# A change to a kernel

A Trainium2 kernel in raw Bass. Each change is traced through the code before it is run; then its result is given, and at the end why.

## The inputs

From the reference program:

~~~python
D_MODEL = 1024
BATCH = 1
SEQ = 512
DEPTH = 2
DEC_BATCH = 8
DEC_SEQ = 1
PAST_LEN = 1024
PAGE_SIZE = 128
N_A_LAYERS = DEPTH // 2
N_B_LAYERS = DEPTH - N_A_LAYERS
RET_HEADS = 4
RET_DK = D_MODEL // RET_HEADS
RET_DV = 2 * RET_DK
RET_CHUNK = 128
ROPE_BASE = 10000.0
DIFF_HEADS = 8
DIFF_DH = D_MODEL // (2 * DIFF_HEADS)
DIFF_W = DIFF_HEADS * 2 * DIFF_DH
Q_BLOCK = 128
REL_BUCKETS = 32
REL_MAX_DIST = 128
FFN_DIM = 2816
LN_EPS = 1e-5
DEEPNORM_ALPHA = (2.0 * DEPTH) ** 0.25
DEEPNORM_BETA = (8.0 * DEPTH) ** -0.25
kernel_name = "yoco_retention_diffattn_decoder_step"
_drawn_inputs = setup_inputs
def setup_inputs(seed: int = 0) -> dict:
    key = jax.random.key(seed)
    ks = jax.random.split(key, 20)
    f32 = jnp.float32
    n_pages = PAST_LEN // PAGE_SIZE
    n_used = DEC_BATCH * n_pages
    n_pool = n_used + n_used // 4
    def nrm(k, shape, scale):
        return jax.random.normal(k, shape, f32) * scale
    perm = jax.random.permutation(ks[5], n_pool)[:n_used]
    return {
        "x_prompt": nrm(ks[0], (BATCH, SEQ, D_MODEL), 1.0),
        "x_sample": nrm(ks[1], (DEC_BATCH, DEC_SEQ, D_MODEL), 1.0),
        "state_ret": nrm(ks[2], (N_A_LAYERS, DEC_BATCH, RET_HEADS, RET_DK, RET_DV), 0.5),
        "cache_k": nrm(ks[3], (n_pool, PAGE_SIZE, DIFF_HEADS, 2 * DIFF_DH), 1.0),
        "cache_v": nrm(ks[4], (n_pool, PAGE_SIZE, DIFF_HEADS, 2 * DIFF_DH), 1.0),
        "page_table": perm.reshape(DEC_BATCH, n_pages).astype(jnp.int32),
        "ln_g": 1.0 + nrm(ks[6], (DEPTH, 3, D_MODEL), 0.02),
        "ln_b": nrm(ks[7], (DEPTH, 3, D_MODEL), 0.02),
        "ffn_w_in": nrm(ks[8], (DEPTH, 2, D_MODEL, 2 * FFN_DIM), D_MODEL ** -0.5),
        "ffn_w_out": nrm(ks[9], (DEPTH, 2, FFN_DIM, D_MODEL), DEEPNORM_BETA * FFN_DIM ** -0.5),
        "ret_w_in": nrm(ks[10], (N_A_LAYERS, D_MODEL, 2 * RET_HEADS * RET_DK + 2 * RET_HEADS * RET_DV), D_MODEL ** -0.5),
        "ret_w_out": nrm(ks[11], (N_A_LAYERS, RET_HEADS * RET_DV, D_MODEL), DEEPNORM_BETA * (RET_HEADS * RET_DV) ** -0.5),
        "w_kv": nrm(ks[12], (D_MODEL, 2 * DIFF_W), D_MODEL ** -0.5),
        "diff_w_q": nrm(ks[13], (N_B_LAYERS, D_MODEL, DIFF_W), D_MODEL ** -0.5),
        "diff_w_o": nrm(ks[14], (N_B_LAYERS, DIFF_W, D_MODEL), DEEPNORM_BETA * DIFF_W ** -0.5),
        "diff_lambda": nrm(ks[15], (N_B_LAYERS, 4, DIFF_DH), 0.1),
        "diff_subln_g": 1.0 + nrm(ks[16], (N_B_LAYERS, 2 * DIFF_DH), 0.02),
        "rel_bias": nrm(ks[17], (REL_BUCKETS, DIFF_HEADS), 0.5),
    }
def setup_inputs(seed=0):
    import zlib
    import numpy as np
    out = dict(_drawn_inputs(seed))
    spreads = {}
    factors = {'diff_subln_g': 65.531}
    for name, (base, spread) in spreads.items():
        noise = np.random.default_rng([zlib.crc32(name.encode()), seed]).standard_normal(out[name].shape)
        drawn = base * np.exp(spread * noise) if base else spread * noise
        out[name] = __import__('jax').numpy.asarray(drawn.astype(out[name].dtype))
    for name, factor in factors.items():
        out[name] = (out[name] * factor).astype(out[name].dtype)
    return out
~~~

## The kernel

This version passes the check below. Parts that the changes do not touch are left out, as marked.

~~~python
import math
from contextlib import ExitStack
import numpy as np
import concourse.bass as bass
from concourse import mybir
F32 = mybir.dt.float32
F32R = mybir.dt.float32r
I32 = mybir.dt.int32
ACT = mybir.ActivationFunctionType
ALU = mybir.AluOpType
AX = mybir.AxisListType
P = 128
D = 1024
SEQ = 512
DEC = 8
T = SEQ + DEC
HALF = T // 2
KT = D // P
FFN = 2816
FT = FFN // P
DEPTH = 2
PAST = 1024
PAGE = 128
NPG = PAST // PAGE
RH = 4
DK = D // RH
DV = 2 * DK
DH = 64
NH = 8
TB = SEQ // P
# ... lines 31 to 35 left out
UC = 256
UK = 8
# ... lines 38 to 41 left out
UB, UNITS = {}, 0
for _name, _nu in STAGES:
    UB[_name] = UNITS
    UNITS += _nu
def trunk_kernel(nc, x_t, w_in, w_out, w_ret_in, w_ret_out, w_q, w_kv, w_o, ln_g, ln_b, state,
# ... lines 47 to 50 left out
    with ctx:
        base = [(nc.sbuf_base + 31) // 32 * 32]
        def at(name, shape, dt, off):
            return nc.alloc_sbuf_tensor_at(name, shape, dt, offset=off)
# ... lines 55 to 60 left out
        def sem(name):
            return ctx.enter_context(nc.semaphore(name))
        WR = new("WR", [P, 2, UK, UC])
        WH = new("WH", [P, 2, UK, UC], F32R)
        WL = new("WL", [P, 2, UK, UC], F32R)
        XH = new("XH", [P, KT, T], F32R)
        XL = new("XL", [P, KT, T], F32R)
        off_hh = base[0]
        HH = new("HH", [P, FT, T], F32R)
        off_hl = base[0]
        HL = new("HL", [P, FT, T], F32R)
        off_x = base[0]
        X = new("X", [P, KT, T])
        off_ft = base[0]
        SG = new("SG", [P, 2, T])
        HF = new("HF", [P, 2, T])
        IDN = new("IDN", [P, P])
        ONES = new("ONES", [P, P])
        LNG = new("LNG", [P, 6, KT])
        LNB = new("LNB", [P, 6, KT])
        COL = new("COL", [P, 16])
        BD = new("BD", [P, NPG, NH, 2])
        BN = new("BN", [P, NH, 2])
        PTAB = new("PTAB", [1, DEC * NPG], I32)
        off_sp = base[0]
        EPS_LN, EPS_1, SUBG, NLAM, LAMW = (COL[:, i:i + 1] for i in range(5))
# ... lines 87 to 106 left out
        RQ = at("RQ", [P, 2, T], F32, off_x)
        RK = at("RK", [P, 2, T], F32, off_x + 4160)
        RT = at("RT", [P, T], F32, off_x + 8320)
        PT = at("PT", [P, 1280], F32, off_x + 10400)
        COS = at("COS", [P, T], F32, off_sp)
        SIN = at("SIN", [P, T], F32, off_sp + 2080)
        SPR = at("SPR", [P, 2, DV], F32, off_sp + 4160)
        V8 = at("V8", [DEC, DV], F32, off_sp + 8256)
        RX = at("RX", [P, 2, T], F32, off_ft)
# ... lines 116 to 131 stand in the diff
        VN = at("VN", [P, NH, DEC], F32, off_sp + 4608)
        ST = at("ST", [P, 16], F32, off_sp + 4864)
        V8D = at("V8D", [DEC, D], F32, off_sp + 4928)
        VS = at("VS", [P, 2, T], F32, off_ft)
        small = [at(f"DS{i}", [P, P], F32, off_ft + 512 * i) for i in range(8)]
        M1, DG, PRD, SN, MB, SUMS, RC, WN = small
        WD = at("WD", [P, DEC, NPG, NH], F32, off_ft + 4160)
        end = max(off_sp + 8256 + DV * 4, off_sp + 4928 + D * 4)
        assert end <= nc.sbuf_usable_end, end - nc.sbuf_usable_end
        PS = ctx.enter_context(nc.psum_tensor("PS", [P, 8, 512], F32))
# ... lines 142 to 144 left out
        half_done = sem("half_done")
        gate_ready = [sem("gate_ready0"), sem("gate_ready1")]
        h_ready = [sem("h_ready0"), sem("h_ready1")]
        hh_ready = sem("hh_ready")
        hl_ready = sem("hl_ready")
# ... lines 150 to 160 left out
        xl_ready = sem("xl_ready")
# ... lines 162 to 174 left out
        g_ready = [sem("g_ready0"), sem("g_ready1")]
# ... lines 176 to 207 left out
        og_lo = sem("og_lo")
# ... lines 209 to 219 left out
        v_out = sem("v_out")
        head_copied = sem("head_copied")
        strip_loaded = [sem("strip_loaded0"), sem("strip_loaded1")]
        sc_done = sem("sc_done")
        ss_ready = sem("ss_ready")
        mx_ready = sem("mx_ready")
        ex_ready = sem("ex_ready")
        rc_ready = sem("rc_ready")
        s0n_ready = sem("s0n_ready")
        ww_ready = sem("ww_ready")
        wtr_done = sem("wtr_done")
        wt_ready = sem("wt_ready")
        pv_done = sem("pv_done")
        of_ready = sem("of_ready")
        pt_loaded = sem("pt_loaded")
        page_loaded = [sem(f"page_loaded{i}") for i in range(4)]
        page_used = [sem(f"page_used{i}") for i in range(4)]
        sca_ready = sem("sca_ready")
# ... lines 238 to 248 left out
        soft_step = sem("soft_step")
        res_done = [sem("res_done0"), sem("res_done1")]
        acc_zero = sem("acc_zero")
        dof_ready = sem("dof_ready")
# ... lines 253 to 259 stand in the diff
        on_lo = sem("on_lo")
        y_out = sem("y_out")
        block = ctx.enter_context(nc.Block())
        def halves(ap):
            return ap.rearrange("p (h c) -> p h c", h=2)
        def tile_ps(c):
# ... lines 266 to 271 stand in the diff
            def load(src, u, r, nk):
                sp.wait_ge(lo_ready, u * 2 + r)
                sp.dma_start(WR[:, r, 0:nk, :], src).then_inc(raw_loaded[r], 16)
            def ffn_loads(n):
                u_in, u_out = UB[f"in{n}"] // 2, UB[f"out{n}"] // 2
                with sp.Fori(0, 11) as i:
                    for r in range(2):
                        load(w_in[bass.ds(i * 2 + (22 * n + r), 1)].rearrange("a p k c -> (a p) k c"),
                             i + u_in, r, UK)
                with sp.Fori(0, 2) as i:
                    for j in range(6):
                        k0 = UK * (j % 3)
                        nk = min(UK, FT - k0)
# ... lines 285 to 326 left out
        def _(pool):
# ... lines 328 to 339 left out
            def strip(h):
                return (bias_rep[bass.ds(h, 1), P - 1:P - 1 + P * (LINE - 1)]
                        .rearrange("a (p c) -> (a p) c", p=P)[:, 0:SEQ])
# ... lines 343 to 376 left out
            pool.wait_ge(half_done, 2 * UB["q"])
            pool.memset(QB[:, :, :, :], 0.0).then_inc(qb_zero, 1)
            for i in range(4):
                pool.wait_ge(k_ready[0], i + 1)
                pool.wait_ge(k_ready[1], i + 1)
                pool.dma_start(k_t[:, bass.ds(i * 2, 2), :], KTT[:, bass.ds(i * 2, 2), :]).then_inc(k_out, 16)
            pool.wait_ge(dvt_ready, 8 * TB // 2)
            for j in range(TB):
                pool.dma_start(v_p[j], VTOK[:, j, :]).then_inc(v_out, 16)
            pool.wait_ge(v8d_ready, 8)
# ... lines 387 to 405 stand in the diff
                pool.wait_ge(strip_loaded[r], 16 * (NH // 2))
                pool.wait_ge(s_out[r], 16 * RH * 4)
            pool.wait_ge(spr_out, 16 * RH)
            pool.wait_ge(k_out, 16 * 4)
            pool.wait_ge(v_out, 16 * (TB + 1))
            pool.wait_ge(v8_out, 16 * RH)
# ... lines 412 to 419 stand in the diff
                    for k in range(nk):
                        for w, a, n in ((WH, xh, 0), (WH, xl, 1), (WL, xh, 2)):
                            for h in range(2):
                                mm = pe.matmul(PS[:, 2 * c + h, 0:HALF], w[:, r, k, c * P:c * P + P],
                                               a[:, k0 + k, h * HALF:(h + 1) * HALF],
                                               start=(first and k == 0 and n == 0),
                                               stop=(last and k == nk - 1 and n == 2))
                    mm.then_inc(half_done, 1)
            def plain(stage, n, ready, base):
                with pe.Fori(0, n // 2) as i:
# ... lines 430 to 445 stand in the diff
                    mm = pe.matmul(PS[:, 4 + h, 0:HALF], ONES[:, :], ACC[:, h * HALF:(h + 1) * HALF],
                                   start=True, stop=True)
                mm.then_inc(mean_ready, 1)
                for d in range(KT):
                    pe.wait_ge(sq_ready, KT * n + d + 1)
                    for h in range(2):
                        mm = pe.matmul(PS[:, 6 + h, 0:HALF], ONES[:, :], SQ[:, d % 2, h * HALF:(h + 1) * HALF],
                                       start=(d == 0), stop=(d == KT - 1))
# ... lines 454 to 465 left out
            pe.wait_ge(xl_ready, KT * 2)
            with pe.Fori(0, RH) as h:
                for j in range(6):
                    free = ((g_ready, 0), (rope_in, 1), (rope_in, 2), (v_ready, 1), (v_ready, 2), (g_ready, 1))[j]
# ... lines 470 to 518 left out
                for g in range(2):
                    mm = pe.matmul(PS[:, 4 + g, 0:HALF], ONES[:, :], RA[:, 1, g * HALF:(g + 1) * HALF],
# ... lines 521 to 523 left out
                pe.wait_ge(ro_ready, h * 4 + 4)
                for e in range(4):
                    pe.wait_ge(rn_sq, h * 4 + e + 1)
                    for g in range(2):
# ... lines 528 to 537 stand in the diff
            ffn(2, 3)
            layer_norm(3)
            pe.wait_ge(xl_ready, KT * 5)
            plain("q", 4, q_ready, 0)
# ... lines 542 to 546 left out
            with pe.Fori(0, 2) as i:
                for r in range(2):
                    unit(i * 2 + (UB["kv"] + 4 + r), r, UK, 0, XH, XL, True, True, (vs_ready, i * 2 + r))
                    for c in range(2):
                        pe.wait_ge(vs_ready[c], i * 2 + (r + 1))
                        pe.wait_ge(dvt_ready, i * 8 + 4 * r + 2 * c)
                        for jb in range(TB):
                            mm = pe.transpose(PS[:, 4 + jb // 2, (jb % 2) * P:(jb % 2 + 1) * P],
                                              VS[:, c, jb * P:(jb + 1) * P], IDN[:, :])
                            if jb % 2:
                                mm.then_inc(dvt_done, 1)
                        pe.wait_ge(v8d_ready, i * 4 + 2 * r + c)
# ... lines 559 to 634 stand in the diff
        @block.scalar
        def _(act):
            def ahead(half_u, r, first=False):
                act.wait_ge(raw_loaded[r], half_u * 16 + 16)
                if not first:
                    act.wait_ge(half_done, half_u * 4 + (2 * r - 2))
                act.activation(WH[:, r, :, :], WR[:, r, :, :], ACT.Copy).then_inc(hi_ready, 1)
            def ffn(n):
                u0 = UB[f"in{n}"] // 2
                with act.Fori(0, 11) as i:
                    for c in range(2):
                        act.wait_ge(half_done, i * 4 + (4 * u0 + c + 1))
                        act.wait_ge(h_ready[c], i + 11 * n)
                        act.activation(halves(SG[:, c, :]), tile_ps(c), ACT.Silu).then_inc(gate_ready[c], 1)
                    ahead(i + (u0 + 1), 0)
                    for c in range(2):
                        act.wait_ge(h_ready[c], i + (11 * n + 1))
                        act.activation(HH[:, bass.ds(i * 2 + c, 1), :].rearrange("p a c -> p (a c)"),
                                       HF[:, c, :], ACT.Copy).then_inc(hh_ready, 1)
# ... lines 654 to 689 left out
            with act.Fori(0, RH) as h:
                for j in range(6):
                    for c in range(2):
                        act.wait_ge(half_done, h * 12 + (4 * ub + 2 * j + c + 1))
                        if j < 2:
                            act.wait_ge(rope_step, h * 12 + 6 * j)
                            act.wait_ge(rn_sqm, h * 4)
                            a = act.activation(halves(RX[:, c, :]), tile_ps(c), ACT.Copy,
                                               scale=1.0 if j == 0 else DK ** -0.5)
# ... lines 699 to 729 left out
                for b in range(DEC):
                    for t in range(2):
                        act.wait_ge(sn_ready, h * 16 + max(0, 2 * b + t - 1))
                        act.activation(TMP[:, t, :], VBC[:, b, :], ACT.Copy,
                                       scale=RK[:, t, SEQ + b:SEQ + b + 1]).then_inc(kv_ready, 1)
# ... lines 735 to 761 left out
            with act.Fori(0, 2) as i:
                for r in range(2):
                    for c in range(2):
                        act.wait_ge(half_done, i * 4 + (4 * uq + 2 * r + c + 1))
# ... lines 766 to 769 left out
            with act.Fori(0, 2) as i:
                for r in range(2):
                    for c in range(2):
                        act.wait_ge(half_done, i * 4 + (4 * uk + 2 * r + c + 1))
# ... lines 774 to 777 left out
            with act.Fori(0, 2) as i:
                for r in range(2):
                    for c in range(2):
                        act.wait_ge(half_done, i * 4 + (4 * uk + 8 + 2 * r + c + 1))
                        kept = i * 4 if r == 0 else i * 4 + (c + 1)
                        act.wait_ge(v8d_done, kept)
                        act.wait_ge(vn_ready, kept)
# ... lines 785 to 826 stand in the diff
                    ahead(i + (u0 + 1), r)
            layer_norm(4)
            ffn(3)
            layer_norm(5)
        @block.vector
        def _(dve):
# ... lines 833 to 837 left out
            def residual(d, pair, c, half, ln, scale, parts=False):
                x = X[:, bass.ds(d, 1), :].rearrange("p a (h c) -> p (a h) c", h=2)
                xf = X[:, bass.ds(d, 1), :].rearrange("p a c -> p (a c)")
                dve.wait_ge(half_done, half)
                if not parts:
                    dve.scalar_tensor_tensor(x, tile_ps(c), scale, x, ALU.mult, ALU.add).then_inc(res_done[c], 1)
                    dve.wait_ge(res_done[c], pair + (4 * ln + 1))
                else:
                    hi = XH[:, bass.ds(d, 1), :].bitcast(F32).rearrange("p a (h c) -> p (a h) c", h=2)
                    lo = XL[:, bass.ds(d, 1), :].bitcast(F32).rearrange("p a c -> p (a c)")
                    dve.scalar_tensor_tensor(x, tile_ps(c), scale, hi, ALU.mult, ALU.add).then_inc(res_done[c], 1)
                    dve.wait_ge(res_done[c], pair + (4 * ln + 1))
                    dve.tensor_tensor(xf, xf, lo, ALU.add).then_inc(y_ready, 1)
                    dve.wait_ge(y_ready, d + (KT * (ln // 4) + 1))
                dve.wait_ge(acc_ready, d + KT * ln)
                dve.tensor_tensor(ACC[:, :], ACC[:, :], xf, ALU.add).then_inc(acc_ready, 1)
            def clear_acc(ln):
                dve.memset(ACC[:, :], 0.0).then_inc(acc_zero, 1)
                dve.wait_ge(acc_zero, ln + 1)
# ... lines 857 to 872 left out
            def ffn(n):
# ... lines 874 to 888 left out
                ln = (0, 2, 3, 5)[n]
# ... lines 890 to 995 left out
            dve.wait_ge(spr_out, 16 * RH)
# ... lines 997 to 1007 left out
            for m in range(2):
                dve.tensor_copy(QB[m * DH:(m + 1) * DH, :, :, m],
                                QT[m * DH:(m + 1) * DH, :, SEQ:T].rearrange("p h b -> p b h")).then_inc(qb_ready, 1)
# ... lines 1011 to 1013 left out
            with dve.Fori(0, 2) as i:
                for r in range(2):
                    for c in range(2):
                        n = 2 * r + c
                        dve.wait_ge(vs_ready[c], i * 2 + (r + 1))
                        dve.tensor_copy(VN[:, bass.ds(i * 4 + n, 1), :].rearrange("p a c -> p (a c)"),
                                        VS[:, c, SEQ:T]).then_inc(vn_ready, 1)
                        for g in range(2):
                            dve.wait_ge(dvt_done, i * 8 + (2 * n + g + 1))
                            dve.tensor_copy(VTOK[:, 2 * g:2 * g + 2, bass.ds(i * 512 + n * P, P)],
                                            PS[:, 4 + g, 0:2 * P].rearrange("p (j e) -> p j e", j=2)
                                            ).then_inc(dvt_ready, 1)
# ... lines 1026 to 1061 stand in the diff
            dve.wait_ge(sca_ready, DEC)
            dve.tensor_reduce(M1[:, :].rearrange("p (b m) -> p b m", b=DEC), SCA[:, :, :, :].rearrange("p b g m -> p b m g"),
                              AX.X, ALU.max).then_inc(pagemax_ready, 1)
            dve.tensor_tensor(PRD[:, 0:DEC * NH].rearrange("p (b h) -> p b h", b=DEC),
                              QT[:, :, SEQ:T].rearrange("p h b -> p b h"), KTT[:, :, SEQ:T].rearrange("p h b -> p b h"),
                              ALU.mult).then_inc(newprod_ready, 1)
            dve.wait_ge(pagemax_turned, 1)
            dve.tensor_reduce(MC, PS[:, 4, 0:P], AX.X, ALU.max).then_inc(soft_step, 1)
            step(1)
            dve.tensor_scalar(DG[:, :], IDN[:, :], MC, None, ALU.mult).then_inc(maxdiag_ready, 1)
            dve.wait_ge(newscore_done, 1)
            sn = SN[:, :].rearrange("p (b h m) -> p b h m", b=DEC, m=2)
            for m in range(2):
                dve.scalar_tensor_tensor(sn[:, :, :, m], PS[:, (6, 2)[m], 0:DEC * NH].rearrange("p (b h) -> p b h", b=DEC),
                                         DH ** -0.5, BN[:, :, m].unsqueeze(1).to_broadcast([P, DEC, NH]),
                                         ALU.mult, ALU.add).then_inc(soft_step, 1)
# ... lines 1078 to 1083 left out
            dve.tensor_tensor(SCA[:, :, :, :], SCA[:, :, :, :], over_pages(MB), ALU.subtract).then_inc(shifted, 1)
            dve.tensor_tensor(SN[:, :], SN[:, :], MB[:, :], ALU.subtract).then_inc(shifted, 1)
            dve.wait_ge(dec_exp, 2)
            dve.tensor_reduce(SUMS[:, :].rearrange("p (b m) -> p b m", b=DEC),
                              SCA[:, :, :, :].rearrange("p b g m -> p b m g"), AX.X, ALU.add).then_inc(pagesum_ready, 1)
            dve.wait_ge(sum_spread, 1)
            dve.tensor_tensor(RC[:, :], PS[:, 7, 0:P], SN[:, :], ALU.add).then_inc(soft_step, 1)
            step(5)
            dve.reciprocal(RC[:, :], RC[:, :]).then_inc(soft_step, 1)
            step(6)
            rc1 = RC[:, :].rearrange("p (x m) -> p x m", m=2)[:, :, 1]
            dve.tensor_scalar(rc1, rc1, NLAM, None, ALU.mult).then_inc(soft_step, 1)
            step(7)
            dve.tensor_tensor(SCA[:, :, :, :], SCA[:, :, :, :], over_pages(RC), ALU.mult).then_inc(soft_step, 1)
            dve.tensor_tensor(SN[:, :], SN[:, :], RC[:, :], ALU.mult).then_inc(soft_step, 1)
            step(9)
            sca = SCA[:, :, :, :].rearrange("p b g (h m) -> p (b g h) m", m=2)
            dve.tensor_tensor(WD[:, :, :, :].rearrange("p b g h -> p (b g h)"), sca[:, :, 0], sca[:, :, 1], ALU.add
# ... lines 1102 to 1112 stand in the diff
                              ).then_inc(new_step, 1)
# ... lines 1114 to 1126 stand in the diff
                for r in range(2):
                    for c in range(2):
                        residual(i * 4 + (2 * r + c), i * 2 + r, c, i * 4 + (4 * u0 + 2 * r + c + 1), 4,
                                 1.0 / ALPHA, True)
# ... lines 1131 to 1163 left out
def kernel(x_prompt, x_sample, state_ret, cache_k, cache_v, page_table, ln_g, ln_b, ffn_w_in, ffn_w_out,
# ... lines 1165 to 1204 left out
    outs = {"y_t": (P, KT, T), "state_p": (RH, P, 2, DV), "state_s": (DEC, RH, P, 2, DV), "k_t": (P, NH, T),
# ... lines 1206 to 1219 left out
~~~

## The check

Each version is built for the chip and then run in the instruction-level simulator with its race detector on. The run must end, and the outputs must be finite and agree with the reference within bounds. A version can fail by a data race, a semaphore race, a deadlock, NaN or inf, wrong values, a read of memory that it has not written, or a refusal by the build. The simulator fills memory that was never written with NaN and refuses most reads of bytes that still belong to an earlier tile. The race detector takes semaphore waits and drains, with what follows from them, as order. Queue order serves between TensorE's matmuls and transposes, except in the row-tile case below; on another engine it does not order a compute instruction's write after an earlier compute instruction's read, whatever the distance. It also counts as data races, when nothing orders them, two engines on one PSUM bank and 32-partition quadrant, reads included; two matmuls from different row tiles of one tiling mode into one bank and quadrant; and two Pool instructions in which different Q7 cores both read or both write the same 16 partitions, the cores being counted from each operand's start partition. A wait on an engine's compute instruction covers its earlier compute instructions. Most reads of SBUF or PSUM bytes last written under another tensor's name are refused, padding included.

## Change 1, to the kernel above

~~~diff
--- before.py
+++ after.py
@@ -116,16 +116,16 @@
         RA = at("RA", [P, 2, T], F32, off_ft + 4160)
         QT = at("QT", [P, NH, T], F32, off_hh)
         KTT = at("KTT", [P, NH, T], F32, off_hh + 16640)
-        WT = at("WT", [P, TB, SEQ], F32, off_hh + 33280)
+        WT = at("WT", [P, 1280], F32, off_hh + 33280)
         STRIP = at("STRIP", [P, 2, SEQ], F32, off_hh + 41472)
         OF = at("OF", [P, NH, T], F32, off_hl)
         o = off_hl + 16640
         VTOK = at("VTOK", [P, TB, D], F32, o)
-        SS = at("SS", [P, 2, SEQ], F32, o + 16384)
-        WW = at("WW", [P, SEQ], F32, o + 20480)
-        QHD = at("QHD", [P, SEQ], F32, o + 22528)
-        KHD = at("KHD", [P, SEQ], F32, o + 24576)
-        VHD = at("VHD", [P, TB, P], F32, o + 26624)
+        SS = [at("SS0", [P, 2, SEQ], F32, o + 16384), at("SS1", [P, 2, SEQ], F32, off_sp + 4928)]
+        QHD = [at("QHD0", [P, SEQ], F32, o + 22528), at("QHD1", [P, SEQ], F32, off_ft + 6208)]
+        KHD = [at("KHD0", [P, SEQ], F32, o + 20480), at("KHD1", [P, SEQ], F32, off_hh + 38400)]
+        VHD = [at("VHD0", [P, TB, P], F32, o + 26624), at("VHD1", [P, TB, P], F32, o + 24576)]
+        RSN = at("RSN", [P, NH, T], F32, off_hh + 16640)
         PG = at("PG", [P, 4, D], F32, off_x)
         SCA = at("SCA", [P, DEC, NPG, 2 * NH], F32, off_sp)
         QB = at("QB", [P, DEC, NH, 2], F32, off_sp + 4096)
@@ -253,7 +253,7 @@
         new_step = sem("new_step")
         on_sq = sem("on_sq")
         on_mm = sem("on_mm")
-        on_step = sem("on_step")
+        on_ln = sem("on_ln")
         on_rs = sem("on_rs")
         on_mul = sem("on_mul")
         on_hi = sem("on_hi")
@@ -266,6 +266,8 @@
             return PS[:, 2 * c:2 * c + 2, 0:HALF]
         def strip_at(jb):
             return sum(SEQ - P * j for j in range(jb))
+        def turned_at(qb):
+            return P * qb * (qb + 1) // 2
         @block.sync
         def _(sp):
             sp.dma_start(X[:, :, :], x_t).then_inc(x_loaded, 16)
@@ -387,19 +389,16 @@
             pool.dma_start(v_s, V8D[:, :]).then_inc(v_out, 16)
             for r in range(2):
                 pool.dma_start(STRIP[:, r, :], strip(r)).then_inc(strip_loaded[r], 16)
-            def head_pair(i, more):
-                for r in range(2):
-                    pool.wait_ge(pv_done, i * 2 + r)
-                    for dst, src in ((QHD[:, :], QT[:, bass.ds(i * 2 + r, 1), 0:SEQ]),
-                                     (KHD[:, :], KTT[:, bass.ds(i * 2 + r, 1), 0:SEQ])):
-                        pool.tensor_copy(dst, src.rearrange("p a c -> p (a c)")).then_inc(head_copied, 1)
-                    pool.tensor_copy(VHD[:, :, :], VTOK[:, :, bass.ds(i * (2 * P) + r * P, P)]
-                                     ).then_inc(head_copied, 1)
-                    if more:
-                        pool.wait_ge(ss_ready, i * 16 + 8 * (r + 1))
-                        pool.dma_start(STRIP[:, r, :], strip(i * 2 + (r + 2))).then_inc(strip_loaded[r], 16)
-            for i in range(NH // 2):
-                head_pair(i, i < NH // 2 - 1)
+            for h in range(NH):
+                r = h % 2
+                if h >= 2:
+                    pool.wait_ge(pv_done, h - 1)
+                pool.tensor_copy(QHD[r][:, :], QT[:, h, 0:SEQ]).then_inc(head_copied, 1)
+                pool.tensor_copy(KHD[r][:, :], KTT[:, h, 0:SEQ]).then_inc(head_copied, 1)
+                pool.tensor_copy(VHD[r][:, :, :], VTOK[:, :, h * P:(h + 1) * P]).then_inc(head_copied, 1)
+                if 1 <= h < NH - 1:
+                    pool.wait_ge(ss_ready, 8 * h)
+                    pool.dma_start(STRIP[:, 1 - r, :], strip(h + 1)).then_inc(strip_loaded[1 - r], 16)
             pool.wait_ge(x_ready, 6 * KT)
             pool.dma_start(y_t, X[:, :, :]).then_inc(y_out, 16)
             for r in range(2):
@@ -412,8 +411,24 @@
             pool.wait_ge(y_out, 16)
         @block.tensor
         def _(pe):
-            def unit(u, r, nk, k0, xh, xl, first, last, free):
+            def unit(u, r, nk, k0, xh, xl, first, last, free, fresh=None):
                 pe.wait_ge(lo_ready, u + 2)
+                if fresh:
+                    for c in range(2):
+                        if first and free:
+                            pe.wait_ge(free[0][c], free[1])
+                    for k in range(nk):
+                        pe.wait_ge(fresh[0], fresh[1] + k + 1)
+                        for c in range(2):
+                            for w, a, n in ((WH, xh, 0), (WH, xl, 1), (WL, xh, 2)):
+                                for h in range(2):
+                                    mm = pe.matmul(PS[:, 2 * c + h, 0:HALF], w[:, r, k, c * P:c * P + P],
+                                                   a[:, k0 + k, h * HALF:(h + 1) * HALF],
+                                                   start=(first and k == 0 and n == 0),
+                                                   stop=(last and k == nk - 1 and n == 2))
+                            if k == nk - 1:
+                                mm.then_inc(half_done, 1)
+                    return
                 for c in range(2):
                     if first and free:
                         pe.wait_ge(free[0][c], free[1])
@@ -430,16 +445,22 @@
                     for r in range(2):
                         unit(i * 2 + (UB[stage] + r), r, UK, 0, XH, XL, True, True, (ready, i * 2 + (base + r)))
             def ffn(n, ln):
-                pe.wait_ge(xl_ready, KT * (ln + 1))
-                with pe.Fori(0, 11) as i:
-                    unit(i * 2 + UB[f"in{n}"], 0, UK, 0, XH, XL, True, True, (h_ready, i + 11 * n))
+                def pair(i, fresh):
+                    unit(i * 2 + UB[f"in{n}"], 0, UK, 0, XH, XL, True, True,
+                         (h_ready, i + 11 * n) if n or not fresh else None, fresh)
                     unit(i * 2 + (UB[f"in{n}"] + 1), 1, UK, 0, XH, XL, True, True, (gate_ready, i + (11 * n + 1)))
-                pe.wait_ge(hl_ready, FT * (n + 1))
-                with pe.Fori(0, 2) as i:
+                pair(0, (xl_ready, KT * ln))
+                with pe.Fori(1, 11) as i:
+                    pair(i, None)
+                def outs(i, fresh):
                     for j in range(6):
                         k0 = UK * (j % 3)
-                        unit(i * 6 + (UB[f"out{n}"] + j), j % 2, min(UK, FT - k0), k0, HH, HL,
-                             j % 3 == 0, j % 3 == 2, (res_done, i * 2 + (4 * ln + j // 3)))
+                        unit(i * 6 + (UB[f"out{n}"] + j), j % 2, min(UK, FT - k0), k0, HH, HL, j % 3 == 0,
+                             j % 3 == 2, (h_ready, 11 * (n + 1)) if fresh and j == 0 else
+                             (res_done, i * 2 + (4 * ln + j // 3)),
+                             (hl_ready, FT * n + k0) if fresh and j < 3 else None)
+                outs(0, True)
+                outs(1, False)
             def layer_norm(n):
                 pe.wait_ge(acc_ready, KT * (n + 1))
                 for h in range(2):
@@ -528,10 +549,11 @@
                         mm = pe.matmul(PS[:, 6 + g, 0:HALF], ONES[:, :], RX[:, e % 2, g * HALF:(g + 1) * HALF],
                                        start=(e == 0), stop=(e == 3))
                     mm.then_inc(rn_sqm, 1)
-            pe.wait_ge(og_lo, 4 * RH)
-            with pe.Fori(0, 4) as i:
+            for i in range(4):
                 for r in range(2):
-                    unit(i * 2 + (UB["ret_out"] + r), r, UK, UK * r, HH, HL, r == 0, r == 1, (res_done, i + 4))
+                    unit(i * 2 + (UB["ret_out"] + r), r, UK, UK * r, HH, HL, r == 0, r == 1,
+                         (res_done, i + 4) if i else (g_ready, 2 * RH),
+                         (og_lo, UK * r) if i == 0 else None)
             layer_norm(1)
             ffn(1, 2)
             layer_norm(2)
@@ -559,76 +581,92 @@
                         pe.transpose(PS[0:DEC, 6, 0:P], VS[:, c, SEQ:T], IDN[:, :]).then_inc(v8d_done, 1)
             pe.wait_ge(qb_ready, 2)
             pe.wait_ge(v8d_ready, 8)
-            with pe.Fori(0, NH // 2) as i:
-                for r in range(2):
-                    pe.wait_ge(head_copied, i * 6 + 3 * r + 3)
-                    for qb in range(TB):
-                        n = qb + 4 * r
-                        kw = (qb + 1) * P
-                        pe.wait_ge(ss_ready, i * 16 + 2 * n)
-                        for m in range(2):
-                            mm = pe.matmul(PS[:, 4 + m, 0:kw], QHD[m * DH:(m + 1) * DH, qb * P:(qb + 1) * P],
-                                           KHD[m * DH:(m + 1) * DH, 0:kw], start=True, stop=True)
-                        mm.then_inc(sc_done, 1)
-                        for pg in (2 * qb, 2 * qb + 1):
-                            pe.wait_ge(page_loaded[pg % 4], i * 64 + 32 * r + 16 * (pg // 4) + 16)
-                            if pg == 0:
-                                pe.wait_ge(sca_ready, i * 2 + r)
-                            for hd in range(NH):
-                                mm = pe.matmul(PS[:, 0, pg * 16 + 2 * hd:pg * 16 + 2 * hd + 2],
-                                               PG[:, pg % 4, hd * P:(hd + 1) * P],
-                                               QB[:, bass.ds(i * 2 + r, 1), hd, :].rearrange("p a m -> p (a m)"),
-                                               start=True, stop=True)
-                            mm.then_inc(page_used[pg % 4], 1)
-                        pe.wait_ge(ww_ready, i * 8 + n + 1)
-                        pe.wait_ge(wt_ready, i * 8 + n)
+            def scores(i, part, n):
+                r, qb = n // TB, n % TB
+                kw = (qb + 1) * P
+                if qb == 0:
+                    pe.wait_ge(head_copied, i * 6 + (12 * part + 3 * r + 3))
+                pe.wait_ge(ss_ready, i * 16 + (32 * part + 2 * max(n - 1, 0)))
+                for m in range(2):
+                    mm = pe.matmul(PS[:, (4, 2)[n % 2] + m, 0:kw], QHD[r][m * DH:(m + 1) * DH, qb * P:(qb + 1) * P],
+                                   KHD[r][m * DH:(m + 1) * DH, 0:kw], start=True, stop=True)
+                mm.then_inc(sc_done, 1)
+            def k_pages(i, r, a, pages):
+                for pg in pages:
+                    pe.wait_ge(page_loaded[pg % 4], i * 128 + (64 * r + 32 * a + 16 * (pg // 4) + 16))
+                    if pg == 0:
+                        pe.wait_ge(sca_ready, i * 4 + max(0, 2 * r + a - 1))
+                    for hd in range(NH):
+                        mm = pe.matmul(PS[:, a, pg * 16 + 2 * hd:pg * 16 + 2 * hd + 2],
+                                       PG[:, pg % 4, hd * P:(hd + 1) * P],
+                                       QB[:, bass.ds(i * 4 + (2 * r + a), 1), hd, :].rearrange("p a m -> p (a m)"),
+                                       start=True, stop=True)
+                    mm.then_inc(page_used[pg % 4], 1)
+            def v_pages(i, r, a, pages):
+                for pg in pages:
+                    pe.wait_ge(page_loaded[pg % 4], i * 128 + (64 * r + 32 * a + 16 * (pg // 4) + 16 + 16 * 16))
+                    if pg == 0:
+                        pe.wait_ge(dof_ready, i * 4 + max(0, 2 * r + a - 1))
+                    for hd in range(NH):
+                        mm = pe.matmul(PS[:, a, hd:hd + 1], PG[:, pg % 4, hd * P:(hd + 1) * P],
+                                       WD[:, bass.ds(i * 4 + (2 * r + a), 1), pg, hd:hd + 1].rearrange("p a m -> p (a m)"),
+                                       start=(pg == 0 and hd == 0), stop=(pg == NPG - 1),
+                                       skip_group_check=True)
+                    mm.then_inc(page_used[pg % 4], 1)
+            def heads(part, pages):
+                with pe.Fori(0, NH // 4) as i:
+                    scores(i, part, 0)
+                    for n in range(2 * TB):
+                        r, qb = n // TB, n % TB
+                        if n + 1 < 2 * TB:
+                            scores(i, part, n + 1)
+                        pages(i, r, qb // 2, range(4 * (qb % 2), 4 * (qb % 2) + 4))
+                        pe.wait_ge(ww_ready, i * 8 + (16 * part + n + 1))
+                        pe.wait_ge(wt_ready, i * 8 + (16 * part + n))
                         for kb in range(qb + 1):
-                            mm = pe.transpose(PS[:, 6, kb * P:(kb + 1) * P], WW[:, kb * P:(kb + 1) * P], IDN[:, :])
+                            mm = pe.transpose(PS[:, 6, kb * P:(kb + 1) * P], SS[n % 2][:, 0, kb * P:(kb + 1) * P],
+                                              IDN[:, :])
                         mm.then_inc(wtr_done, 1)
-                    pe.wait_ge(wt_ready, i * 8 + 4 * r + 4)
-                    pe.wait_ge(of_ready, i * 2 + r)
-                    for kb in range(TB):
-                        mm = pe.matmul(PS[:, 7, kb * P:SEQ], VHD[:, kb, :], WT[:, kb, kb * P:SEQ],
-                                       start=(kb == 0), stop=(kb == TB - 1))
-                    mm.then_inc(pv_done, 1)
+                        if qb == TB - 1:
+                            pe.wait_ge(wt_ready, i * 8 + (16 * part + n + 1))
+                            pe.wait_ge(of_ready, i * 2 + (4 * part + r))
+                            for q in range(TB):
+                                for kb in range(q + 1):
+                                    mm = pe.matmul(PS[:, 7, q * P:(q + 1) * P], VHD[r][:, kb, :],
+                                                   WT[:, turned_at(q) + kb * P:turned_at(q) + (kb + 1) * P],
+                                                   start=(kb == 0), stop=(kb == q))
+                            mm.then_inc(pv_done, 1)
+            heads(0, k_pages)
             pe.wait_ge(pagemax_ready, 1)
-            pe.wait_ge(ss_ready, 8 * NH)
+            pe.wait_ge(ss_ready, 4 * NH)
             pe.transpose(PS[:, 4, 0:P], M1[:, :], IDN[:, :]).then_inc(pagemax_turned, 1)
             pe.wait_ge(maxdiag_ready, 1)
             pe.matmul(PS[:, 5, 0:P], ONES[:, :], DG[:, :], start=True, stop=True).then_inc(max_spread, 1)
             pe.wait_ge(newprod_ready, 1)
-            pe.wait_ge(wt_ready, 4 * NH)
+            pe.wait_ge(wt_ready, 2 * NH)
             for m in range(2):
                 mm = pe.matmul(PS[:, (6, 2)[m], 0:DEC * NH], ONES[m * DH:(m + 1) * DH, :],
                                PRD[m * DH:(m + 1) * DH, 0:64], start=True, stop=True)
             mm.then_inc(newscore_done, 1)
             pe.wait_ge(pagesum_ready, 1)
-            pe.wait_ge(of_ready, NH)
+            pe.wait_ge(of_ready, NH // 2)
             pe.matmul(PS[:, 7, 0:P], ONES[:, :], SUMS[:, :], start=True, stop=True).then_inc(sum_spread, 1)
             pe.wait_ge(wd_ready, 1)
-            with pe.Fori(0, DEC // 2) as i:
-                for r in range(2):
-                    pe.wait_ge(dof_ready, i * 2 + r)
-                    for pg in range(NPG):
-                        pe.wait_ge(page_loaded[pg % 4], i * 64 + 32 * r + (16 * (pg // 4) + 16 + 16 * 16))
-                        for hd in range(NH):
-                            mm = pe.matmul(PS[:, r, hd:hd + 1], PG[:, pg % 4, hd * P:(hd + 1) * P],
-                                           WD[:, bass.ds(i * 2 + r, 1), pg, hd:hd + 1].rearrange("p a m -> p (a m)"),
-                                           start=(pg == 0 and hd == 0), stop=(pg == NPG - 1),
-                                           skip_group_check=True)
-                        mm.then_inc(page_used[pg % 4], 1)
+            heads(1, v_pages)
+            pe.wait_ge(dof_ready, DEC)
+            pe.wait_ge(of_ready, NH)
+            pe.wait_ge(ss_ready, 8 * NH)
+            pe.wait_ge(wt_ready, 4 * NH)
             for d in range(NH):
                 pe.wait_ge(on_sq, d + 1)
-                if d >= 1:
-                    pe.wait_ge(on_rs, d)
+                if d >= 2:
+                    pe.wait_ge(on_ln, d - 1)
                 for g in range(2):
-                    mm = pe.matmul(PS[:, 6 + g, 0:HALF], ONES[:, :], SG[:, d % 2, g * HALF:(g + 1) * HALF],
+                    mm = pe.matmul(PS[:, (6, 4)[d % 2] + g, 0:HALF], ONES[:, :], SG[:, d % 2, g * HALF:(g + 1) * HALF],
                                    start=True, stop=True)
                 mm.then_inc(on_mm, 1)
-            pe.wait_ge(on_lo, NH)
-            with pe.Fori(0, 2) as i:
-                for r in range(2):
-                    unit(i * 2 + (UB["o"] + r), r, UK, 0, HH, HL, True, True, (res_done, i * 2 + (4 * 4 + r)))
+            for j in range(4):
+                unit(UB["o"] + j, j % 2, UK, 0, HH, HL, True, True, (res_done, 4 * 4 + j), (on_lo, 0) if j == 0 else None)
             layer_norm(4)
             ffn(3, 5)
             layer_norm(5)
@@ -785,42 +823,46 @@
                         a = act.activation(halves(VS[:, c, :]), tile_ps(c), ACT.Copy)
                         a.then_inc(vs_ready[c], 1)
                     ahead(i + (uk + 3), r)
-            with act.Fori(0, NH // 2) as i:
-                for r in range(2):
-                    for qb in range(TB):
-                        n = qb + 4 * r
-                        kw = (qb + 1) * P
-                        act.wait_ge(mx_ready, i * 8 + n + 1)
-                        for m in range(2):
-                            act.activation(SS[:, m, 0:kw], SS[:, m, 0:kw], ACT.Exp, bias=ST[:, m:m + 1],
-                                           accum_out=ST[:, 2 + m:3 + m]).then_inc(ex_ready, 1)
-                        act.wait_ge(wtr_done, i * 8 + n + 1)
+            def exps(i, part, n):
+                kw = (n % TB + 1) * P
+                o = 8 * (n % 2)
+                act.wait_ge(mx_ready, i * 8 + (16 * part + n + 1))
+                for m in range(2):
+                    act.activation(SS[n % 2][:, m, 0:kw], SS[n % 2][:, m, 0:kw], ACT.Exp, bias=ST[:, o + m:o + m + 1],
+                                   accum_out=ST[:, o + 2 + m:o + 3 + m]).then_inc(ex_ready, 1)
+            def heads(part):
+                with act.Fori(0, NH // 4) as i:
+                    exps(i, part, 0)
+                    for n in range(2 * TB):
+                        r, qb = n // TB, n % TB
+                        if n + 1 < 2 * TB:
+                            exps(i, part, n + 1)
+                        act.wait_ge(wtr_done, i * 8 + (16 * part + n + 1))
                         if qb == 0:
-                            act.wait_ge(pv_done, i * 2 + r)
-                        act.activation(WT[:, 0:qb + 1, qb * P:(qb + 1) * P],
-                                       PS[:, 6, 0:kw].rearrange("p (k c) -> p k c", c=P), ACT.Copy).then_inc(wt_ready, 1)
-                    act.wait_ge(pv_done, i * 2 + r + 1)
-                    act.activation(OF[:, bass.ds(i * 2 + r, 1), 0:SEQ].rearrange("p a c -> p (a c)"), PS[:, 7, :],
-                                   ACT.Copy).then_inc(of_ready, 1)
+                            act.wait_ge(pv_done, i * 2 + (4 * part + r))
+                        act.activation(WT[:, turned_at(qb):turned_at(qb + 1)], PS[:, 6, 0:(qb + 1) * P], ACT.Copy
+                                       ).then_inc(wt_ready, 1)
+                        if qb == TB - 1:
+                            act.wait_ge(pv_done, i * 2 + (4 * part + r + 1))
+                            act.activation(OF[:, bass.ds(i * 2 + (4 * part + r), 1), 0:SEQ]
+                                           .rearrange("p a c -> p (a c)"), PS[:, 7, :], ACT.Copy).then_inc(of_ready, 1)
+            heads(0)
             act.wait_ge(shifted, 1)
             act.activation(SCA[:, :, :, :], SCA[:, :, :, :], ACT.Exp).then_inc(dec_exp, 1)
             act.wait_ge(shifted, 2)
             act.activation(SN[:, :], SN[:, :], ACT.Exp).then_inc(dec_exp, 1)
-            act.wait_ge(new_step, 2)
+            heads(1)
             for d in range(NH):
-                if d >= 2:
-                    act.wait_ge(on_mm, d - 1)
-                act.activation(SG[:, d % 2, :], OF[:, d, :], ACT.Square).then_inc(on_sq, 1)
                 act.wait_ge(on_mm, d + 1)
-                if d >= 2:
-                    act.wait_ge(on_mul, d - 1)
-                act.activation(halves(HF[:, d % 2, :]), PS[:, 6:8, 0:HALF], ACT.Ln, bias=EPS_1,
-                               scale=1.0 / (2 * DH)).then_inc(on_step, 1)
-                act.wait_ge(on_step, d + 1)
-                act.activation(HF[:, d % 2, :], HF[:, d % 2, :], ACT.Exp, scale=-0.5).then_inc(on_rs, 1)
-            for d in range(NH):
-                act.wait_ge(on_mul, d + 1)
-                act.activation(HH[:, d, :], OF[:, d, :], ACT.Copy).then_inc(on_hi, 1)
+                act.activation(halves(RSN[:, d, :]), PS[:, (6, 4)[d % 2]:(6, 4)[d % 2] + 2, 0:HALF], ACT.Ln, bias=EPS_1,
+                               scale=1.0 / (2 * DH)).then_inc(on_ln, 1)
+            for d in range(NH + 1):
+                if d < NH:
+                    act.wait_ge(on_ln, d + 1)
+                    act.activation(RSN[:, d, :], RSN[:, d, :], ACT.Exp, scale=-0.5).then_inc(on_rs, 1)
+                if d >= 1:
+                    act.wait_ge(on_mul, d)
+                    act.activation(HH[:, d - 1, :], OF[:, d - 1, :], ACT.Copy).then_inc(on_hi, 1)
             u0 = UB["o"] // 2
             with act.Fori(0, 2) as i:
                 for r in range(2):
@@ -1026,36 +1068,56 @@
                         dve.wait_ge(v8d_done, i * 4 + (n + 1))
                         dve.tensor_copy(V8D[:, bass.ds(i * 512 + n * P, P)], PS[0:DEC, 6, 0:P]).then_inc(v8d_ready, 1)
                     ahead(i + (uk + 3), r)
-            with dve.Fori(0, NH // 2) as i:
-                for r in range(2):
-                    dve.wait_ge(strip_loaded[r], i * 16 + 16)
-                    for qb in range(TB):
-                        n = qb + 4 * r
-                        kw = (qb + 1) * P
-                        j0 = SEQ - kw
-                        dve.wait_ge(sc_done, i * 8 + (n + 1))
-                        dve.wait_ge(ww_ready, i * 8 + n)
-                        for m in range(2):
-                            dve.scalar_tensor_tensor(SS[:, m, 0:kw], PS[:, 4 + m, 0:kw], DH ** -0.5,
-                                                     STRIP[:, r, j0:j0 + kw], ALU.mult, ALU.add).then_inc(ss_ready, 1)
-                        dve.wait_ge(ss_ready, i * 16 + (2 * n + 2))
-                        dve.tensor_reduce(ST[:, 0:2], SS[:, :, 0:kw], AX.X, ALU.max, negate=True).then_inc(mx_ready, 1)
-                        dve.wait_ge(ex_ready, i * 16 + (2 * n + 2))
-                        dve.reciprocal(ST[:, 4:6], ST[:, 2:4]).then_inc(rc_ready, 1)
-                        dve.wait_ge(rc_ready, i * 16 + (2 * n + 1))
-                        dve.tensor_tensor(ST[:, 6:7], ST[:, 5:6], NLAM, ALU.mult).then_inc(rc_ready, 1)
-                        dve.tensor_scalar(SS[:, 0, 0:kw], SS[:, 0, 0:kw], ST[:, 4:5], None, ALU.mult
-                                          ).then_inc(s0n_ready, 1)
-                        dve.wait_ge(rc_ready, i * 16 + (2 * n + 2))
-                        dve.wait_ge(s0n_ready, i * 8 + (n + 1))
-                        dve.wait_ge(wtr_done, i * 8 + n)
-                        dve.scalar_tensor_tensor(WW[:, 0:kw], SS[:, 1, 0:kw], ST[:, 6:7], SS[:, 0, 0:kw],
-                                                 ALU.mult, ALU.add).then_inc(ww_ready, 1)
-                    dve.wait_ge(page_used[3], i * 4 + (2 * r + 2))
-                    dve.scalar_tensor_tensor(
-                        SCA[:, bass.ds(i * 2 + r, 1), :, :].rearrange("p a g m -> p (a g m)"), PS[:, 0, 0:P],
-                        DH ** -0.5, BD[:, :, :, :].rearrange("p g h m -> p (g h m)"), ALU.mult, ALU.add
-                    ).then_inc(sca_ready, 1)
+            dve.wait_ge(v_out, 16 * (TB + 1))
+            def biased(i, part, n):
+                r, qb = n // TB, n % TB
+                kw = (qb + 1) * P
+                j0 = SEQ - kw
+                ss = SS[n % 2]
+                if qb == 0:
+                    dve.wait_ge(strip_loaded[r], i * 16 + (32 * part + 16))
+                dve.wait_ge(sc_done, i * 8 + (16 * part + n + 1))
+                dve.wait_ge(wtr_done, i * 8 + (16 * part + max(n - 1, 0)))
+                for m in range(2):
+                    dve.scalar_tensor_tensor(ss[:, m, 0:kw], PS[:, (4, 2)[n % 2] + m, 0:kw], DH ** -0.5,
+                                             STRIP[:, r, j0:j0 + kw], ALU.mult, ALU.add).then_inc(ss_ready, 1)
+                dve.wait_ge(ss_ready, i * 16 + (32 * part + 2 * n + 2))
+                dve.tensor_reduce(ST[:, 8 * (n % 2):8 * (n % 2) + 2], ss[:, :, 0:kw], AX.X, ALU.max, negate=True
+                                  ).then_inc(mx_ready, 1)
+            def weights(i, part, n):
+                kw = (n % TB + 1) * P
+                o = 8 * (n % 2)
+                ss = SS[n % 2]
+                dve.wait_ge(ex_ready, i * 16 + (32 * part + 2 * n + 2))
+                dve.reciprocal(ST[:, o + 4:o + 6], ST[:, o + 2:o + 4]).then_inc(rc_ready, 1)
+                dve.wait_ge(rc_ready, i * 16 + (32 * part + 2 * n + 1))
+                dve.tensor_tensor(ST[:, o + 6:o + 7], ST[:, o + 5:o + 6], NLAM, ALU.mult).then_inc(rc_ready, 1)
+                dve.tensor_scalar(ss[:, 0, 0:kw], ss[:, 0, 0:kw], ST[:, o + 4:o + 5], None, ALU.mult
+                                  ).then_inc(s0n_ready, 1)
+                dve.wait_ge(rc_ready, i * 16 + (32 * part + 2 * n + 2))
+                dve.wait_ge(s0n_ready, i * 8 + (16 * part + n + 1))
+                dve.scalar_tensor_tensor(ss[:, 0, 0:kw], ss[:, 1, 0:kw], ST[:, o + 6:o + 7], ss[:, 0, 0:kw],
+                                         ALU.mult, ALU.add).then_inc(ww_ready, 1)
+            def k_scores(i, r, a):
+                dve.wait_ge(page_used[3], i * 8 + (4 * r + 2 * a + 2))
+                dve.scalar_tensor_tensor(
+                    SCA[:, bass.ds(i * 4 + (2 * r + a), 1), :, :].rearrange("p a g m -> p (a g m)"), PS[:, a, 0:P],
+                    DH ** -0.5, BD[:, :, :, :].rearrange("p g h m -> p (g h m)"), ALU.mult, ALU.add
+                ).then_inc(sca_ready, 1)
+            def v_sums(i, r, a):
+                dve.wait_ge(page_used[3], i * 8 + (4 * r + 2 * a + 2 + 2 * DEC))
+                dve.tensor_copy(OF[:, :, bass.ds(i * 4 + (SEQ + 2 * r + a), 1)].rearrange("p h a -> p (h a)"),
+                                PS[:, a, 0:NH]).then_inc(dof_ready, 1)
+            def heads(part, sequence_done):
+                with dve.Fori(0, NH // 4) as i:
+                    biased(i, part, 0)
+                    for n in range(2 * TB):
+                        if n + 1 < 2 * TB:
+                            biased(i, part, n + 1)
+                        weights(i, part, n)
+                        if n % 2:
+                            sequence_done(i, n // TB, (n % TB) // 2)
+            heads(0, k_scores)
             MC = COL[:, 10:11]
             def step(n):
                 dve.wait_ge(soft_step, n)
@@ -1102,11 +1164,7 @@
                               ).then_inc(wd_ready, 1)
             snx = SN[:, :].rearrange("p (x m) -> p x m", m=2)
             dve.tensor_tensor(WN[:, 0:DEC * NH], snx[:, :, 0], snx[:, :, 1], ALU.add).then_inc(soft_step, 1)
-            with dve.Fori(0, DEC // 2) as i:
-                for r in range(2):
-                    dve.wait_ge(page_used[3], i * 4 + (2 * r + 2 + 2 * DEC))
-                    dve.tensor_copy(OF[:, :, bass.ds(i * 2 + (SEQ + r), 1)].rearrange("p h a -> p (h a)"),
-                                    PS[:, r, 0:NH]).then_inc(dof_ready, 1)
+            heads(1, v_sums)
             step(10)
             own = M1[:, 0:DEC * NH].rearrange("p (h b) -> p h b", b=DEC)
             dve.tensor_tensor(own, WN[:, 0:DEC * NH].rearrange("p (b h) -> p h b", b=DEC), VN[:, :, :], ALU.mult
@@ -1114,13 +1172,21 @@
             dve.wait_ge(new_step, 1)
             dve.wait_ge(dof_ready, DEC)
             dve.tensor_tensor(OF[:, :, SEQ:T], OF[:, :, SEQ:T], own, ALU.add).then_inc(new_step, 1)
+            dve.wait_ge(of_ready, NH)
+            dve.wait_ge(new_step, 2)
             for d in range(NH):
-                dve.wait_ge(on_rs, d + 1)
-                dve.scalar_tensor_tensor(OF[:, d, :], OF[:, d, :], SUBG, HF[:, d % 2, :], ALU.mult, ALU.mult
-                                         ).then_inc(on_mul, 1)
-            for d in range(NH):
-                dve.wait_ge(on_hi, d + 1)
-                dve.tensor_tensor(HL[:, d, :], OF[:, d, :], HH[:, d, :].bitcast(F32), ALU.subtract).then_inc(on_lo, 1)
+                if d >= 2:
+                    dve.wait_ge(on_mm, d - 1)
+                dve.tensor_tensor(SG[:, d % 2, :], OF[:, d, :], OF[:, d, :], ALU.mult).then_inc(on_sq, 1)
+            for d in range(NH + 1):
+                if d < NH:
+                    dve.wait_ge(on_rs, d + 1)
+                    dve.scalar_tensor_tensor(OF[:, d, :], OF[:, d, :], SUBG, RSN[:, d, :], ALU.mult, ALU.mult
+                                             ).then_inc(on_mul, 1)
+                if d >= 1:
+                    dve.wait_ge(on_hi, d)
+                    dve.tensor_tensor(HL[:, d - 1, :], OF[:, d - 1, :], HH[:, d - 1, :].bitcast(F32), ALU.subtract
+                                      ).then_inc(on_lo, 1)
             clear_acc(4)
             u0 = UB["o"] // 2
             with dve.Fori(0, 2) as i:
~~~

### Trace

1. Hunks in order.
- Allocation: `WT` packed to 1280 columns; `SS`, `QHD`, `KHD`, `VHD` become pairs; `WW` goes; `RSN` lies over `KTT`.
- `on_step` becomes `on_ln`; `turned_at` is added.
- Pool: per-head copies into pairs, strips reloaded one head later.
- PE: `unit` gains `fresh` (per-k waits); `ffn`, `ret_out` and `o` use it. Head tiles are pipelined over banks 4/5 and 2/3, with K pages in part 0 and V pages in part 1 on banks 0/1.
- ACT: `exps` one tile ahead; Ln for all heads, then Exp.
- DVE: `biased`/`weights` split, a `v_out` wait, squares into `SG`.

2. Layout bytes.
- `off_hh`: `RSN` 16640..33280, `WT` 33280..38400, `KHD1` 38400..40448, `STRIP` 41472..45568, under 45760.
- `off_hl`, from o=16640: `SS0` ends at 20480, `KHD0` at 22528, `QHD0` at 24576, `VHD1` at 26624, `VHD0` at 28672. The total is 45312 of 45760.
- `off_ft`: `WD` 4160..6208, `QHD1` 6208..8256, under 8320.
- `off_sp`: `ST` 4864..4928 (16 columns; o=8 reaches column 14), `SS1` 4928..9024, inside the old end. No two live names collide, `RSN` over `KTT` apart.

3. `SS1` covers `V8D` and most of `SPR`. Does a DMA still read them? `dve.wait_ge(spr_out, 16 * RH)` stands earlier, and the new `dve.wait_ge(v_out, 16 * (TB + 1))` counts four `v_p` stores and `v_s`: 80. Both precede the first `biased`.

4. `fresh` in `ffn`. For n=0 there is no free wait and the banks are unused. For n=1, `h_ready` 11 is old, but the first matmul also waits `xl_ready` 17, which follows layer norm 1 and so every residual read of banks 0-3. `outs(0, True)` waits `h_ready` 11(n+1), the last reads of the up tiles, then `hl_ready` FT*n+1 .. FT*n+22 through k0 = 0, 8, 16. Each c increments `half_done` once, c=0 first, as the consumers count.

5. `ret_out`: `og_lo` 1..8, then 9..16. `og_lo` 1 belongs to head 0, so are banks 0-3 free? The free wait is `g_ready` 8, two per head and bank pair. That is the value a fifth head's j=0 would wait for, so the passing head loop relied on the same condition. The retention body between is left out.

6. Pool. Heads 0 and 1 copy at once; h=2 waits `pv_done` 1, h=7 waits 6, freeing the slot of h-2. Strips: h=1 waits `ss_ready` 8 and loads strip 2 into slot 0; h=6 waits 48 and loads strip 7. Each slot ends at 64, as the final wait asks. Partitions align from 0 in every copy, so the Q7 cores keep to their own rows.

7. PE scores: n=0 on banks 4/5, n=1 on 2/3. n=2 waits `ss_ready` 2, which is both biased reads of n=0. n=7 waits 12, covering n=5. At i=1, n=0 waits 16. Bank 2/3 at the start: `v8d_ready` 8 follows the V stage's reads. Good.

8. DVE order is biased 0, biased 1, weights 0, biased 2, and so on. Biased 2 overwrites `SS0` after `wtr_done` 1, which follows `ww_ready` 1 and so DVE's own reads too. Biased 0 of i=1 waits 8. `ST`: `mx` of n=2 rewrites columns 0..1 after weights 0 waited `ex_ready` 2, so ACT's bias read is over. ACT rewrites columns 2..3 only after `mx_ready` 3, which DVE issues past the reciprocal of tile 0 with `rc_ready` waits completing it.

9. Is there a cycle? Tile n=3: PE issues scores 4 (`head_copied` 6, given without a wait), then pages, then waits `ww_ready` 4. DVE weights 3 follows biased 4, which needs `sc_done` 5 and `wtr_done` 3, both already due. ACT runs exps 4 before the `WT` copy of 3; `mx_ready` 5 comes from biased 4. PV then waits `wt_ready` 4. At n=7 nothing is ahead. The chain ends.

10. Packed `WT`: `turned_at` gives 0, 128, 384, 768, 1280. Tile qb=3 writes 512 columns from 768. PV for q sums kb 0..q into its own 128 columns of bank 7. Each q's start clears the bank's written bits, but earlier q groups are complete and data stays, as the Trainium skill says of PSUM's `first_mm`.

11. Pages: sequence s = 4i+2r+a uses bank a. Its first page waits `sca_ready` s-1, which frees s-2. s=0 waits 0, s=2 waits 1, s=7 waits 6. `page_loaded` is 32s+16 or 32s+32; `page_used[3]` 2s+2 gates DVE. V adds 256 and 16. The indices cover 0..7 in both parts.

12. Between parts: `ss_ready` 32 frees banks 2-5, `wt_ready` 16 bank 6, `of_ready` 4 bank 7. Part 1 begins after `wd_ready`, past DVE's reads of banks 2, 4, 5, 6, 7. `QHD1` stays clear of `WD` and the small tiles.

13. Normalisation. `SG` covers the small tiles; `new_step` 2 and `of_ready` 8 come first. PE waits `dof_ready` 8, `ss_ready` 64 and `wt_ready` 32 before banks 6/7 and 4/5; from d=2 `on_ln` d-1 frees the pair. Exp waits `on_ln`; `HL[d-1]` lies on `OF[d-1]` exactly, after `on_hi`.

14. `RSN` over `KTT`: the Pool copies end before `of_ready` 8, and `PRD` is done. The Pool `k_t` stores also read `KTT`, and the only printed `k_out` wait is at Pool's end. Does anything order them? `ffn(3)` already wrote these bytes through `HH`, with no `k_out` wait in the printed ACT code, so the ordering is either in left-out lines or comes with later waits. Here DVE waits `v_out` 80 and `strip_loaded`, later DMAs of the same issuing engine, before anything leading to `RSN`. The Trainium skill says, under HWDGE ordering, that DMA completion is not FIFO per issuing engine; these are Pool's DMAs. The question stays open; the explicit wait may lie in left-out lines, earlier or later.

15. Weighing: the pipeline counts, banks, layouts and dependency chains close. The riskiest access is ACT's `RSN` write over `KTT` against the `k_t` stores. The nearest closing line is the new `v_out` wait, reached from ACT through `on_sq` and `on_mm`, which covers the stores only if an earlier DMA of that queue counts. A pass is forecast, with a data race there as the alternative.

Verdict before the run: it passes the check (chance of passing: 62 in 100).

### Result

The version passed the check.

## Why change 1 passed

A near version failed with a data race:

~~~text
PsumBankConflict: PSUM bank conflict (core 0): PE WRITE(PS) and the earlier DVE READ(PS) both use PSUM bank 0, partitions 0-31, and nothing orders them: the earlier instruction is DVE instruction #83 and engine PE is only synchronized with DVE instructions through #82.
Prior Instruction I-14594 : DVE TensorTensor wait:S[hl_ready]>=R[DVE_tmp_14591] out=[dt.float32@HF_58_set:[[1040, 128], [1, 520]]] in=[dt.float32@SG_57_set:[[1040, 128], [1, 520]], dt.float32@PS_set:[[4096, 128], [512, 2], [1, 260]]] op=AluOpType.mult  update:S[h_ready0]++1
[cut]
~~~

From that version to this one:

~~~diff
--- before.py
+++ after.py
@@ -457,5 +457,6 @@
                         k0 = UK * (j % 3)
                         unit(i * 6 + (UB[f"out{n}"] + j), j % 2, min(UK, FT - k0), k0, HH, HL, j % 3 == 0,
-                             j % 3 == 2, (res_done, i * 2 + (4 * ln + j // 3)) if ln or not fresh else None,
+                             j % 3 == 2, (h_ready, 11 * (n + 1)) if fresh and j == 0 else
+                             (res_done, i * 2 + (4 * ln + j // 3)),
                              (hl_ready, FT * n + k0) if fresh and j < 3 else None)
                 outs(0, True)
@@ -551,5 +552,6 @@
             for i in range(4):
                 for r in range(2):
-                    unit(i * 2 + (UB["ret_out"] + r), r, UK, UK * r, HH, HL, r == 0, r == 1, (res_done, i + 4),
+                    unit(i * 2 + (UB["ret_out"] + r), r, UK, UK * r, HH, HL, r == 0, r == 1,
+                         (res_done, i + 4) if i else (g_ready, 2 * RH),
                          (og_lo, UK * r) if i == 0 else None)
             layer_norm(1)
@@ -652,4 +654,5 @@
             pe.wait_ge(wd_ready, 1)
             heads(1, v_pages)
+            pe.wait_ge(dof_ready, DEC)
             pe.wait_ge(of_ready, NH)
             pe.wait_ge(ss_ready, 8 * NH)
~~~

The riskiest place is where per-k waits let PE start a stage before its whole input is ready. The old `ffn` waited `hl_ready` `FT * (n + 1)` before any output matmul, and the old `ret_out` waited `og_lo` `4 * RH`; those waits also proved that the banks had been read.

With `fresh`, the first matmul of the first output unit waits, of the hidden tiles, only for `hl_ready` FT*n+1, which the first hidden tile meets while DVE may still read banks 0-3 for the last pair. The line that holds is `(h_ready, 11 * (n + 1)) if fresh and j == 0`: eleven increments per FFN on each of `h_ready[0]` and `h_ready[1]`, so the last DVE multiplies out of PSUM are done.

The near version had `(res_done, ...) if ln or not fresh else None` there. For `ln` 0 that is no wait in `outs(0, True)`, and for a later `ln` the count 4*ln was already met by the residuals of the layer norm before. The message does not say which FFN it comes from, but it names exactly this pair: PE's write to bank 0 against the DVE multiply with `h_ready0` as its update, PE being synchronised through DVE #82 and not #83.

The rule, two engines on one PSUM bank and quadrant unordered, stands in the check and in the PSUM page, which calls it a hardware error. The companion lines, `(g_ready, 2 * RH)` and `pe.wait_ge(dof_ready, DEC)`, stand before the other early starts; the second repeats what `on_sq` already orders, since DVE waits `dof_ready` 8 before its squares. No message for them is shown.

The trace in hindsight. The forecast was right. Step 4 decided it: `h_ready` 11(n+1) frees the banks before the early output matmuls. Its ranges recount: `hl_ready` FT*n+1 to FT*n+22, and `xl_ready` 17 for n=1. One count is false: step 11 says that the first page of sequence s waits `sca_ready` s-1, but for s=4 `i * 4 + max(0, 2 * r + a - 1)` gives 4, which is stricter and harmless, because DVE gives that count at the end of the pass before. Step 15 ranks the `RSN` write over `KTT` as riskiest, although the race shown was at step 4's place. Step 14's doubt, whether `k_t` stores are ordered before `RSN`, rested on left-out lines and on whether the wait for a later DMA of that queue covers an earlier one; the pass shows that the detector found no such race and settles nothing about the chip. Step 5 also rested on the left-out retention body, including who increments `g_ready`.

To carry over. When a wait on a whole input is split into per-tile waits, check what else the old wait proved, in particular that another engine had finished reading the PSUM banks the early matmuls write.
